# A change to a kernel

A Trainium2 kernel in Tile. Each change is traced through the code before it is run; then its result is given, and at the end why.

## The inputs

From the reference program:

~~~python
D_MODEL = 2048
BATCH = 1
SEQ = 512
DEPTH = 1
HG_HEADS = 8
HG_DK = 128
HG_DV = 128
HG_FDIM = HG_HEADS * HG_DK
HG_WIDTH = HG_HEADS * HG_DV
HG_CHUNK = 64
NSA_HEADS = 16
NSA_KV = 4
NSA_HG = NSA_HEADS // NSA_KV
HEAD_DIM = 128
NSA_WIDTH = NSA_HEADS * HEAD_DIM
NSA_KVW = NSA_KV * HEAD_DIM
CMP_LEN = 32
CMP_STRIDE = 16
CMP_HIDDEN = 512
SEL_LEN = 64
SEL_TOPK = 16
WINDOW = 512
Q_BLOCK = 128
ROPE_THETA = 500000.0
ROT_DIM = HEAD_DIM // 4
EPS = 1e-6
IN_SPLITS = (HG_FDIM, HG_FDIM, HG_WIDTH, HG_WIDTH,
             NSA_WIDTH,
             NSA_KVW, NSA_KVW, NSA_KVW, NSA_KVW, NSA_KVW, NSA_KVW,
             3 * NSA_HEADS, NSA_WIDTH,
             2 * D_MODEL)
IN_COLS = sum(IN_SPLITS)
kernel_name = "hgrn2_nsa_gated_hybrid"
_first_inputs = setup_inputs
_narrow_inputs = setup_inputs
~~~

The reference program's inputs, by name, type and shape:

~~~text
x: float32 [1, 512, 2048]
norm_w: float32 [1, 2048]
w_in: float32 [1, 2048, 15408]
hg_lb_logits: float32 [2, 1024]
hg_norm_w: float32 [1, 128]
cmp_k_pos: float32 [1, 32, 128]
cmp_k_w1: float32 [1, 4096, 512]
cmp_k_b1: float32 [1, 512]
cmp_k_w2: float32 [1, 512, 128]
cmp_v_pos: float32 [1, 32, 128]
cmp_v_w1: float32 [1, 4096, 512]
cmp_v_b1: float32 [1, 512]
cmp_v_w2: float32 [1, 512, 128]
w_branch_hg: float32 [1, 1024, 2048]
w_branch_nsa: float32 [1, 2048, 2048]
w_out: float32 [1, 2048, 2048]
final_norm_w: float32 [2048]
~~~

## The kernel

This version passes the check below. Parts that the changes do not touch are left out, as marked.

~~~python
from contextlib import ExitStack
import numpy as np
import concourse.bass as bass
import concourse.tile as tile
from concourse import mybir
F32 = mybir.dt.float32
F32R = mybir.dt.float32r
U8 = mybir.dt.uint8
AF = mybir.ActivationFunctionType
OP = mybir.AluOpType
AX = mybir.AxisListType
P = 128
S = 512
D = 2048
KD = D // P
NG = 26
HG = 8
GROUPS = 4
HPG = 4
DH = 128
CLEN = 32
CSTR = 16
NC = 31
CH = 512
ROT = 32
THETA = 500000.0
EPS = 1e-6
NEG = -1e30
SCALE = DH ** -0.5
C_HQ, C_HF, C_HI, C_HZ = 0, 1024, 2048, 3072
C_Q = 4096
C_KC, C_VC, C_KS, C_VS, C_KW, C_VW = 6144, 6656, 7168, 7680, 8192, 8704
C_G = 9216
C_Z = 9264
C_M = 11312
LEVELS = (2, 4, 8, 16)
R_LB, R_HGW, R_KB, R_VB, R_KP, R_VP, N_ROWS = 0, 16, 17, 21, 25, 57, 89
N_MASK = len(LEVELS) * 64 + 64 + 128
CF_ID, CF_CAUSAL, CF_CADD, CF_CMUL, CF_COS, CF_SIN, CF_N = 0, 128, 640, 768, 896, 1408, 1920
# ... lines 40 to 65 left out
def body(tc, a, out):
    nc = tc.nc
    w_in = a["w_in"]
    def pool(name, **kw):
        return tc.tile_pool(name=name, bufs=1, **kw)
# ... lines 71 to 73 left out
    wp = top.enter_context(pool("w"))
    pp = top.enter_context(pool("ps", space=bass.MemoryType.PSUM))
    PS = {"pj": 3, "sc": 2, "pt": 2, "po": 1}
    psum = lambda tag: pp.tile([P, S], F32, name=tag, bufs=PS[tag])
    bank = lambda: psum("pj")
    sbank = lambda: psum("sc")
    tbank = lambda: psum("pt")
    turn = {"n": 0}
    def lbank():
        turn["n"] += 1
        return psum(("sc", "pt")[turn["n"] % 2])
    ident = consts.tile([P, P], F32, name="ident")
    cm = consts.tile([P, N_MASK], U8, name="cm")
    sv = consts.tile([P, N_ROWS], F32, name="sv")
    lbt = consts.tile([P, HG], F32, name="lbt")
    omlb = consts.tile([P, HG], F32, name="omlb")
    nomlb = consts.tile([P, HG], F32, name="nomlb")
    ones = consts.tile([P, P], F32R, name="ones")
    epst = consts.tile([P, 1], F32, name="epst")
    ohg_d = dram.tile([HG, P, S], F32, name="ohg_d")
    ons_d = dram.tile([GROUPS * HPG, P, S], F32, name="ons_d")
    gat_d = dram.tile([2, KD, P, S], F32, name="gat_d")
    part_d = dram.tile([KD, P, S], F32, name="part_d")
    z_d = dram.tile([GROUPS * HPG, P, S], F32, name="z_d")
    def load_w(src, k0, nk, *cols, raw=None, hi=None, lo=None, urgent=True):
        wd = sum(n for _, n in cols)
        raw = raw or wp.tile([P, 1024], F32, name="wr", bufs=3)
        hi = hi or wp.tile([P, 1024], F32R, name="wh", bufs=2)
        lo = lo or wp.tile([P, 1024], F32R, name="wl", bufs=2)
        n = nk * wd
        v = lambda t: t[:, :n].rearrange("p (k c) -> p k c", k=nk)
        o = 0
        for c0, w in cols:
            nc.sync.dma_start(v(raw)[:, :, o:o + w],
                              src[k0 * P:(k0 + nk) * P, c0:c0 + w].rearrange("(k p) c -> p k c", p=P))
            o += w
        with tc.high_priority() if urgent else ExitStack():
            nc.scalar.copy(hi[:, :n], raw[:, :n])
            nc.vector.tensor_tensor(lo[:, :n], raw[:, :n], hi[:, :n].bitcast(F32), op=OP.subtract)
        return v(hi), v(lo)
    def split(hi, lo, src):
        nc.scalar.copy(hi, src)
        nc.vector.tensor_tensor(lo, src, hi.bitcast(F32), op=OP.subtract)
    def mm3(acc, lh, ll, rh, rl, start, stop, **kw):
        nc.tensor.matmul(acc, lhsT=lh, rhs=rh, start=start, stop=False, **kw)
        nc.tensor.matmul(acc, lhsT=lh, rhs=rl, start=False, stop=False, **kw)
        nc.tensor.matmul(acc, lhsT=ll, rhs=rh, start=False, stop=stop, **kw)
    def proj_units(acc, src, c0, ncol, xh, xl, nk):
        for k0 in range(0, nk, 8):
            wh, wl = load_w(src, k0, 8, (c0, ncol))
            for k in range(8):
                mm3(acc, wh[:, k], wl[:, k], xh[:, k0 + k], xl[:, k0 + k],
                    k0 + k == 0, k0 + k == nk - 1)
                yield
    def proj_v(vb, cols):
        for k0 in range(0, KD, 4):
            wh, wl = load_w(w_in, k0, 4, *cols)
            for k in range(4):
                for i in range(4):
                    kk = k0 + k
                    ts = slice(i * P, (i + 1) * P)
                    mm3(vb[i // 2][:, (i % 2) * 256:(i % 2) * 256 + 256], xh[:, kk, ts], xl[:, kk, ts],
                        wh[:, k], wl[:, k], kk == 0 and i % 2 == 0, kk == KD - 1, skip_group_check=True)
                    yield
    def merge_gates(n0, n1, pl, tag="mg"):
        for n in range(n0, n1):
            acc = bank()
            yield from proj_units(acc, w_in, C_M + n * P, P, xh, xl, KD)
            st = pl.tile([P, S], F32, name=tag, bufs=2)
            nc.scalar.activation(st, acc, AF.Sigmoid)
            nc.gpsimd.dma_start(gat_d[n // KD, n % KD], st)
    def z_units(n0, n1, pl, tag="mg"):
        for n in range(n0, n1):
            acc = bank()
            yield from proj_units(acc, w_in, C_Z + n * DH, DH, xh, xl, KD)
            st = pl.tile([P, S], F32, name=tag, bufs=2)
            nc.scalar.activation(st, acc, AF.Sigmoid)
            nc.vector.tensor_tensor(st, acc, st, op=OP.mult)
            nc.gpsimd.dma_start(z_d[n], st)
    def sevens(src, c_lo, c_hi, kh, side, chain, keeps, done):
        X, Y = chain
        s1, s2, s5 = keeps
        h = S // 2
        def block(r, c0):
            return src[r * kh * P:(r + 1) * kh * P, c0:c0 + P].rearrange("(k p) c -> p k c", p=P)
        v = lambda t: t[:, :kh * P].rearrange("p (k c) -> p k c", k=kh)
        def load(r, c0, dst=None):
            if dst is None:
                dst = wp.tile([P, 1024], F32, name="wr", bufs=3)
            nc.sync.dma_start(v(dst), block(r, c0))
            return dst
        def add(dst, r, c0):
            nc.gpsimd.dma_start(v(dst), block(r, c0), accum_op=OP.add)
        def parts(raw):
            hi, lo = (wp.tile([P, 1024], F32R, name=n, bufs=2) for n in ("wh", "wl"))
            with tc.high_priority():
                split(hi[:, :kh * P], lo[:, :kh * P], raw[:, :kh * P])
            return v(hi), v(lo)
        def product(acc, p, w, first):
            av = acc.rearrange("p (b t) -> p b t", b=2)
            for k in range(kh):
                x = side(p, k)
                nc.tensor.matmul(av, lhsT=w[0][:, k], rhs=x, start=first and k == 0, stop=False, skip_group_check=True)
                nc.tensor.matmul(av[:, 0], lhsT=w[1][:, k], rhs=x[:, 0], start=False, stop=k == kh - 1,
                                 skip_group_check=True)
                if k % 2:
                    yield
        load(0, c_lo, X)
        A = bank()
        w = parts(X)
        add(X, 0, c_hi)
        load(0, c_hi, Y)
        yield from product(A, 0, w, True)
        nc.scalar.copy(s1, A)
        B = bank()
        w = parts(X)
        add(Y, 1, c_hi)
        add(X, 1, c_hi)
        yield from product(B, 1, w, True)
        nc.scalar.copy(s5, B)
        b22 = load(1, c_hi)
        w, w2 = parts(X), parts(b22)
        add(X, 1, c_lo)
        yield from product(A, 2, w, False)
        nc.scalar.copy(s2, A)
        yield from product(B, 3, w2, False)
        nc.vector.tensor_tensor(s2, B, s2, op=OP.add)
        yield from product(A, 4, parts(Y), False)
        nc.vector.tensor_tensor(s5, A, s5, op=OP.add)
        b21 = load(1, c_lo)
        B = bank()
        yield from product(B, 5, parts(b21), True)
        nc.vector.tensor_tensor(s2[:, :h], s2[:, :h], s2[:, h:], op=OP.add)
        nc.vector.tensor_tensor(s2[:, h:], s5[:, :h], s5[:, h:], op=OP.add)
        nc.vector.tensor_tensor(s1, B, s1, op=OP.add)
        nc.vector.tensor_tensor(s1[:, :h], s1[:, :h], s1[:, h:], op=OP.add)
        yield from product(A, 6, parts(X), False)
        nc.scalar.copy(s5[:, :h], A[:, h:])
        nc.vector.tensor_tensor(s1[:, h:], A[:, :h], s5[:, :h], op=OP.add)
        done(s1, s2)
    def proj_t(*args):
        weave(proj_units(*args), 0)
    def weave(main, n_main, side=(), n_side=0):
        side = iter(side)
        done = 0
        for n, _ in enumerate(main):
            while done * n_main < n * n_side:
                next(side, None)
                done += 1
        for _ in side:
            pass
    xp = ExitStack()
    xpool = xp.enter_context(pool("x"))
    xhl = xpool.tile([P, 2, KD, S], F32R, name="xhl")
    xh, xl = xhl[:, 0], xhl[:, 1]
    gt = xpool.tile([P, 4, 48], F32, name="gt")
    hgp = ExitStack()
    vpool = hgp.enter_context(pool("hgv"))
    xtp = ExitStack()
    xtpool = xtp.enter_context(pool("xt"))
    xt = [xtpool.tile([P, D], F32, name="xt", bufs=4) for _ in range(4)]
    with pool("st_a") as sp:
        wu = []
        def load_x(i):
            for c in (0, D // 2):
                nc.sync.dma_start(xt[i][:, c:c + D // 2], a["x"][0, i * P:(i + 1) * P, c:c + D // 2])
        nwrow = xt[3][0:1, :]
        nc.sync.dma_start(nwrow, a["norm_w"])
        load_x(0)
        nc.scalar.dma_start(ident, a["cf"][:, CF_ID:CF_ID + P])
        nw = sp.tile([P, D], F32, name="nw")
        nc.gpsimd.partition_broadcast(nw, nwrow, channels=P)
        nc.vector.memset(epst, EPS)
        nc.vector.memset(ones.bitcast(F32), 1.0 / P)
        warm = sp.tile([P, 1], F32, name="warm")
        nc.scalar.activation(warm, epst, AF.Sqrt)
        ps = psum("po")
        for _ in range(23):
            nc.tensor.matmul(ps, lhsT=ones, rhs=ones[:, None, :].to_broadcast([P, 4, P]), start=True, stop=True)
        vt = vpool.tile([P, 4, 2, P], F32, name="vt", bufs=2)
        accs = []
        def load_first(k):
            wu.append(load_w(w_in, 4 * k, 4, (C_HI, 256), (C_G, 48), urgent=False,
                             raw=sp.tile([P, 4 * 304], F32, name="wraw", bufs=2),
                             hi=sp.tile([P, 4 * 304], F32R, name="wfh", bufs=4),
                             lo=sp.tile([P, 4 * 304], F32R, name="wfl", bufs=4)))
        def normalise(i):
            x = xt[i]
            ss = sp.tile([P, 2], F32, name="ss", bufs=4)
            h0, h1 = slice(0, D // 2), slice(D // 2, D)
            sq = sp.tile([P, D // 2], F32, name="sq", bufs=1)
            sq2 = sp.tile([P, D // 2], F32, name="sq2", bufs=1)
# ... lines 266 to 268 left out
            for k0 in (8, 12):
                c = slice(k0 * P, (k0 + 4) * P)
                nc.gpsimd.tensor_tensor(x[:, c], x[:, c], nw[:, c], op=OP.mult)
            nc.vector.tensor_tensor(ss[:, :1], ss[:, :1], ss[:, 1:], op=OP.add)
            nc.scalar.activation(ss[:, :1], ss[:, :1], AF.Sqrt, scale=1.0 / D, bias=epst)
            nc.vector.reciprocal(ss[:, :1], ss[:, :1])
            for k0 in range(0, KD, 4):
                c = slice(k0 * P, (k0 + 4) * P)
                if k0 < 8:
                    nc.vector.scalar_tensor_tensor(x[:, c], x[:, c], ss[:, :1], nw[:, c], op0=OP.mult, op1=OP.mult)
                else:
                    nc.vector.tensor_scalar(x[:, c], x[:, c], ss[:, :1], None, op0=OP.mult)
        def transposed(i, k0):
            ts = slice(i * P, (i + 1) * P)
            ps = lbank().rearrange("p (k t) -> p k t", k=4)
            for k in range(4):
                nc.tensor.transpose(ps[:, k], xt[i][:, (k0 + k) * P:(k0 + k + 1) * P], ident)
            split(xh[:, k0:k0 + 4, ts], xl[:, k0:k0 + 4, ts], ps)
        def first(i, k0):
            ts = slice(i * P, (i + 1) * P)
            wh, wl = wu[k0 // 4]
            for k in range(4):
                mm3(accs[i][:, :304], xh[:, k0 + k, ts], xl[:, k0 + k, ts], wh[:, k], wl[:, k],
                    k0 + k == 0, k0 + k == KD - 1)
        normalise(0)
        accs = [psum(t) for t in ("pj", "pj", "pj", "po")]
# ... lines 295 to 302 left out
        rows = sp.tile([N_ROWS, P], F32, name="rows")
        for r0, n, src in ((R_LB, 16, a["hg_lb_logits"].rearrange("o (r c) -> (o r) c", c=P)),
                           (R_HGW, 1, a["hg_norm_w"]),
                           (R_KB, 4, a["cmp_k_b1"].rearrange("o (r c) -> (o r) c", c=P)),
                           (R_VB, 4, a["cmp_v_b1"].rearrange("o (r c) -> (o r) c", c=P)),
                           (R_KP, CLEN, a["cmp_k_pos"][0]),
                           (R_VP, CLEN, a["cmp_v_pos"][0])):
            nc.sync.dma_start(rows[r0:r0 + n, :], src)
        cmf = sp.tile([P, N_MASK], F32, name="cmf")
        nc.sync.dma_start(cmf, a["cm"])
        for i in range(1, 4):
            normalise(i)
            for k0 in range(0, KD, 4):
                transposed(i, k0)
                first(i, k0)
        for i in range(4):
            nc.scalar.copy(vt[:, i].rearrange("p e c -> p (e c)"), accs[i][:, :256])
        for i in range(4):
            nc.scalar.activation(gt[:, i], accs[i][:, 256:304], AF.Sigmoid)
        nc.gpsimd.tensor_copy(cm, cmf)
        ps = lbank()
        nc.tensor.transpose(ps[:, :N_ROWS], rows, ident[:N_ROWS, :N_ROWS])
        nc.vector.tensor_copy(sv, ps[:, :N_ROWS])
        m = sp.tile([P, HG], F32, name="lm")
        e = sp.tile([P, 2, HG], F32, name="le")
# ... lines 328 to 331 left out
        nc.scalar.activation(e, e, AF.Exp)
        nc.vector.tensor_tensor(m, e[:, 0], e[:, 1], op=OP.add)
        nc.vector.reciprocal(m, m)
        nc.vector.tensor_tensor(lbt, e[:, 0], m, op=OP.mult)
        nc.vector.tensor_scalar(omlb, lbt, -1.0, 1.0, op0=OP.mult, op1=OP.add)
        nc.vector.tensor_scalar(nomlb, omlb, -1.0, None, op0=OP.mult)
    vts = {0: vt}
    def values(pr):
        vb = [bank() for _ in range(2)]
        yield from proj_v(vb, ((C_HI + pr * 256, 256),))
        v = vts[pr] = vpool.tile([P, 4, 2, P], F32, name="vt", bufs=2)
        for n in range(2):
            nc.scalar.copy(v[:, 2 * n:2 * n + 2].rearrange("p j e c -> p (j e c)"), vb[n])
    with pool("mg") as mp:
        sx = mp.tile([P, 2, 4, 8, 256], F32R, name="sx")
        H = D // 2
        def sums():
            for t in range(2):
                b = xt[2 + t]
                nc.vector.tensor_tensor(b[:, H:], b[:, H:], b[:, :H], op=OP.subtract)
            for t in range(2):
                b, u = xt[2 + t], xt[t]
                nc.vector.tensor_tensor(b[:, :H], u[:, :H], b[:, :H], op=OP.subtract)
            for t in range(2):
                b, u = xt[2 + t], xt[t]
                nc.vector.scalar_tensor_tensor(u[:, :H], u[:, :H], -1.0, b[:, H:], op0=OP.mult, op1=OP.subtract)
            for t in range(2):
                u = xt[t]
                nc.vector.scalar_tensor_tensor(u[:, H:], u[:, H:], -1.0, u[:, :H], op0=OP.mult, op1=OP.subtract)
            for n, (i0, c0) in enumerate(((2, H), (0, 0), (0, H), (2, 0))):
                for t in range(2):
                    for k0 in (0, 4):
                        ps = lbank().rearrange("p (k t) -> p k t", k=4)
                        for k in range(4):
                            c = c0 + (k0 + k) * P
                            nc.tensor.transpose(ps[:, k], xt[i0 + t][:, c:c + P], ident)
                        ts = slice(t * P, (t + 1) * P)
                        split(sx[:, 0, n, k0:k0 + 4, ts], sx[:, 1, n, k0:k0 + 4, ts], ps)
                        yield
        weave(values(1), 64, sums(), 16)
        def xside(p, k):
            if p in (1, 2, 3, 4):
                return sx[:, :, p - 1, k]
            k, t = {0: (k, 0), 5: (8 + k, 0), 6: (8 + k, 1)}[p]
            return xhl[:, :, k, t * 256:(t + 1) * 256]
        kept = xtpool.tile([P, 4, S], F32, name="xt", bufs=4)
        for n in range(0, NG, 2):
            w = xtpool.tile([P, 2, 1024], F32, name="xt", bufs=4)
            s2 = mp.tile([P, S], F32, name="s2", bufs=2)
            m = n // 2 % 2
            def gates(lo, hi):
                for o, v, sign in ((0, lo, 1.0), (1, hi, -1.0)):
                    nc.scalar.activation(v, v, AF.Sigmoid, scale=sign)
                    nc.gpsimd.dma_start(gat_d[(n + o) // KD, (n + o) % KD], v)
            for _ in sevens(w_in, C_M + n * P, C_M + (n + 1) * P, 8, xside, (w[:, 0], w[:, 1]),
                            (kept[:, m], s2, kept[:, 2 + m]), gates):
                pass
    xtp.close()
    with pool("hg") as hp:
        hgw = sv[:, R_HGW:R_HGW + 1]
        heads = {}
        odd = lambda v: v.rearrange("p j (n two) -> p j n two", two=2)[:, :, :, 1]
        tiles = lambda v: v.rearrange("p (j t) -> p j t", j=4)
        def hg_proj(head):
            pr, e = divmod(head, 2)
            if pr > 1 and not e:
                yield from values(pr)
            pq = bank()
            yield from proj_units(pq, w_in, C_HQ + head * P, P, xh, xl, KD)
            qf = hp.tile([P, 4, 192], F32, name="qf", bufs=2)
            nc.scalar.copy(qf[:, :, 0:P], tiles(pq))
            pz = bank()
            yield from proj_units(pz, w_in, C_HZ + head * P, P, xh, xl, KD)
            pf = bank()
            yield from proj_units(pf, w_in, C_HF + head * P, P, xh, xl, KD)
            sg = hp.tile([P, S], F32, name="sg", bufs=2)
            zs = hp.tile([P, S], F32, name="zs", bufs=2)
            nc.scalar.activation(zs, pz, AF.Sigmoid)
            nc.scalar.activation(sg, pf, AF.Sigmoid)
            nc.vector.tensor_tensor(zs, pz, zs, op=OP.mult)
            heads[head] = sg, qf, zs
        def hg_core(head):
            sg, qf, zs = heads[head]
            vt, e = vts[head // 2], head % 2
            q = qf[:, :, 0:P]
            kt = hp.tile([P, S], F32, name="kt", bufs=2)
            pre = hp.tile([P, S], F32, name="pre", bufs=2)
            suf = hp.tile([P, S], F32, name="suf", bufs=2)
            nc.vector.tensor_scalar(kt, sg, nomlb[:, head:head + 1], omlb[:, head:head + 1],
                                    op0=OP.mult, op1=OP.add)
            nc.vector.tensor_scalar(pre, sg, omlb[:, head:head + 1], lbt[:, head:head + 1],
# ... lines 423 to 425 left out
            ad = hp.tile([P, 4, P], F32, name="ad", bufs=2)
# ... lines 427 to 430 left out
            def grow(h):
                w = h // 2
                half = lambda v: v.rearrange("p (n two w) -> p n two w", two=2, w=w)
                pv, fv = half(pre), half(suf)
                whole = lambda v: v[:, :, w - 1:w].to_broadcast([P, S // h, w])
                nc.gpsimd.tensor_tensor(fv[:, :, 0], fv[:, :, 0], whole(pv[:, :, 1]), op=OP.mult)
                nc.vector.tensor_tensor(pv[:, :, 1], pv[:, :, 1], whole(pv[:, :, 0]), op=OP.mult)
            def decayed(h):
                grow(h)
                half = lambda v: v.rearrange("p (n two h) -> p n two h", two=2, h=h)
                up = lambda v: v.rearrange("p j (m two h) -> p j m two h", two=2, h=h)[:, :, :, 1]
                qk = hp.tile([P, S], F32, name="qk", bufs=3)
                nc.gpsimd.tensor_tensor(half(qk)[:, :, 0], half(kt)[:, :, 0], half(suf)[:, :, 0], op=OP.mult)
                nc.vector.tensor_tensor(up(tiles(qk)), up(q), up(tiles(pre)), op=OP.mult)
                return qk
# ... lines 446 to 485 left out
            kd = hp.tile([P, 3 * P], F32, name="kd", bufs=2)
            qd = hp.tile([P, 3, P], F32, name="qd", bufs=2)
# ... lines 488 to 498 left out
            kn = hp.tile([P, 3 * P], F32, name="kn", bufs=2)
# ... lines 500 to 503 left out
            st = hp.tile([P, 3, P], F32, name="st", bufs=2)
# ... lines 505 to 515 left out
            for j in range(4):
                c = slice(j * P, (j + 1) * P)
                nc.tensor.matmul(po[:, c], lhsT=vt[:, j, e], rhs=ad[:, j], start=True, stop=j == 0)
                if j:
                    nc.tensor.matmul(po[:, c], lhsT=st[:, j - 1], rhs=qd[:, j - 1], start=False, stop=True)
            ow = hp.tile([P, S], F32, name="ow", bufs=2)
            ob = hp.tile([P, S], F32, name="ob", bufs=2)
            nc.scalar.activation(ob, po, AF.Square)
            nc.scalar.copy(ow, po)
            sh = hp.tile([P, S], F32R, name="sh", bufs=1)
            sl = hp.tile([P, S], F32R, name="sl", bufs=1)
            split(sh, sl, ob)
            yield
            yield
            pm = lbank()
            nc.tensor.matmul(pm, lhsT=ones, rhs=sh, start=True, stop=False)
            nc.tensor.matmul(pm, lhsT=ones, rhs=sl, start=False, stop=True)
            nc.scalar.activation(ob, pm, AF.Sqrt, bias=epst)
            nc.vector.reciprocal(ob, ob)
            nc.vector.scalar_tensor_tensor(ow, ow, hgw, ob, op0=OP.mult, op1=OP.mult)
            nc.vector.tensor_tensor(ow, ow, zs, op=OP.mult)
            nc.gpsimd.dma_start(ohg_d[head], ow)
        weave(hg_proj(0), 0)
        for head in range(HG - 1):
            weave(hg_proj(head + 1), 112 if head in (3, 5) else 48, hg_core(head), 17)
        weave(z_units(0, 3, hp), 48, hg_core(HG - 1), 17)
    hgp.close()
    nsa = ExitStack()
    ap = nsa.enter_context(pool("nsa"))
    cf = ap.tile([P, CF_COS - CF_CAUSAL], F32, name="cf")
    rope = ap.tile([ROT, 2 * S], F32, name="rope")
# ... lines 547 to 549 left out
    kcz = [ap.tile([P, GROUPS, 224], F32R, name=n) for n in ("kczh", "kczl")]
    vc_d = dram.tile([124, DH], F32, name="vc_d")
    def roped(ap, acc, dst):
        sh = ap.tile([ROT, S], F32, name="rsh", bufs=1)
        nc.scalar.copy(dst, acc)
        nc.vector.stream_shuffle(sh, dst[:ROT], mask=list(range(16, 32)) + list(range(16)))
        nc.gpsimd.tensor_tensor(sh, sh, sin, op=OP.mult)
        nc.vector.tensor_tensor(dst[:ROT], dst[:ROT], cos, op=OP.mult)
        nc.vector.tensor_tensor(dst[:ROT], dst[:ROT], sh, op=OP.add)
    with pool("cp") as cp:
        raws = []
        for c0 in (C_KC, C_VC):
            raw = cp.tile([P, GROUPS, S], F32, name="craw", bufs=2)
            raws.append(raw)
            for g in range(GROUPS):
                acc = bank()
                proj_t(acc, w_in, c0 + g * DH, DH, xh, xl, KD)
                if c0 == C_KC:
                    roped(cp, acc, raw[:, g])
                else:
                    nc.scalar.copy(raw[:, g], acc)
        og = [cp.tile([P, HG, S], F32R, name=n) for n in ("ogh", "ogl")]
        for h in range(0, HG, 2):
            raw = wp.tile([P, 1024], F32, name="wr", bufs=3)
            nc.sync.dma_start(raw.rearrange("p (h s) -> p h s", h=2), ohg_d[h:h + 2].rearrange("h p s -> p h s"))
            f = lambda t: t[:, h:h + 2].rearrange("p h s -> p (h s)")
            split(f(og[0]), f(og[1]), raw)
        def y_hg():
            for c in range(KD):
                acc = bank()
                yield from proj_units(acc, a["w_branch_hg"], c * P, P, og[0], og[1], HG)
                g = cp.tile([P, S], F32, name="mg", bufs=2)
                nc.scalar.dma_start(g, gat_d[0, c])
                nc.vector.tensor_tensor(g, acc, g, op=OP.mult)
                nc.gpsimd.dma_start(part_d[c], g)
        def both():
            yield from z_units(3, 8, cp)
            yield from y_hg()
        fill = both()
        for b in range(2):
            nc.vector.memset(kcz[b].bitcast(F32), 0.0)
        for b, (w1, w2, pos0, b0) in enumerate(((a["cmp_k_w1"], a["cmp_k_w2"], R_KP, R_KB),
                                                (a["cmp_v_w1"], a["cmp_v_w2"], R_VP, R_VB))):
            w2t = cp.tile([P, 4, DH], F32, name="w2t")
            nc.scalar.dma_start(w2t, w2.rearrange("(n p) c -> p n c", p=P))
            view = raws[b].rearrange("p g (c b) -> p b g c", b=CSTR)
            acc = sbank()
            for l0 in range(0, CLEN, 8):
                fr = cp.tile([P, 8, GROUPS, NC], F32, name="fr", bufs=1)
                fh = cp.tile([P, 8, GROUPS * NC], F32R, name="fh", bufs=2)
                fl = cp.tile([P, 8, GROUPS * NC], F32R, name="fl", bufs=2)
                sh, b1 = divmod(l0, CSTR)
                nc.vector.tensor_tensor(fr, view[:, b1:b1 + 8, :, sh:sh + NC],
                                        sv[:, pos0 + l0:pos0 + l0 + 8, None, None].to_broadcast([P, 8, GROUPS, NC]),
                                        op=OP.add)
                split(fh.rearrange("p l c -> p (l c)"), fl.rearrange("p l c -> p (l c)"),
                      fr.rearrange("p l g c -> p (l g c)"))
                for l in range(0, 8, 2):
                    for _ in range(6 + l // 2 % 2):
                        next(fill, None)
                    wh, wl = load_w(w1, l0 + l, 2, (0, CH), hi=cp.tile([P, 1024], F32R, name="ch", bufs=2),
                                    lo=cp.tile([P, 1024], F32R, name="cl", bufs=2))
                    for n in range(2):
                        mm3(acc[:124], fh[:, l + n], fl[:, l + n], wh[:, n], wl[:, n],
                            l0 + l + n == 0, l0 + l + n == CLEN - 1)
            hs = cp.tile([124, CH], F32, name="hs")
            nc.scalar.copy(hs, acc[:124])
            ps = tbank()
            for n in range(4):
                nc.tensor.transpose(ps[:, n * 124:(n + 1) * 124], hs[:, n * P:(n + 1) * P], ident[:124, :124])
            ht = cp.tile([P, 4, 124], F32, name="ht")
            for n in range(4):
# ... lines 622 to 624 left out
            if b == 0:
                for n in range(4):
                    nc.tensor.matmul(ps[:, :124], lhsT=w2t[:, n], rhs=ht[:, n], start=n == 0, stop=n == 3)
                pv = ps[:, :124].rearrange("p (g c) -> p g c", g=GROUPS)
                split(kcz[0][:, :, 96:96 + NC], kcz[1][:, :, 96:96 + NC], pv)
            else:
                for n in range(4):
                    nc.tensor.matmul(ps[:124, :DH], lhsT=ht[:, n], rhs=w2t[:, n], start=n == 0, stop=n == 3)
                vs = cp.tile([124, DH], F32, name="vs")
                nc.scalar.copy(vs, ps[:124, :DH])
                nc.gpsimd.dma_start(vc_d, vs)
        for _ in fill:
            pass
    ap = nsa.enter_context(pool("at"))
# ... lines 639 to 641 left out
    def nsa_proj(g):
        vb = [bank() for _ in range(2)]
        yield from proj_v(vb, ((C_VS + g * DH, DH), (C_VW + g * DH, DH)))
        vh = ap.tile([P, 4, 2, DH], F32R, name="vh", bufs=2)
        vl = ap.tile([P, 4, 2, DH], F32R, name="vl", bufs=2)
        for n in range(2):
            f = lambda t: t[:, 2 * n:2 * n + 2].rearrange("p j e c -> p (j e c)")
            split(f(vh), f(vl), vb[n])
        q = []
        for h in range(HPG):
            acc = bank()
            yield from proj_units(acc, w_in, C_Q + (g * HPG + h) * DH, DH, xh, xl, KD)
            raw = ap.tile([P, S], F32, name="raw", bufs=2)
            roped(ap, acc, raw)
            qh = ap.tile([P, S], F32R, name="qh", bufs=4)
            ql = ap.tile([P, S], F32R, name="ql", bufs=4)
            split(qh, ql, raw)
            q.append((qh, ql))
        kh = ap.tile([P, 2, S], F32R, name="kh", bufs=1)
        kl = ap.tile([P, 2, S], F32R, name="kl", bufs=1)
        for b, c0 in enumerate((C_KS, C_KW)):
            acc = bank()
            yield from proj_units(acc, w_in, c0 + g * DH, DH, xh, xl, KD)
            raw = ap.tile([P, S], F32, name="raw", bufs=2)
            roped(ap, acc, raw)
            split(kh[:, b], kl[:, b], raw)
        groups[g] = vh, vl, q, kh, kl
    def nsa_core(g):
        vh, vl, q, kh, kl = groups[g]
        vcz = [ap.tile([P, HPG, DH], F32R, name=n) for n in ("vczh", "vczl")]
        raw = ap.tile([P, S], F32, name="raw", bufs=2)
# ... lines 673 to 680 left out
        cs = ap.tile([P, S], F32, name="pc", bufs=1)
# ... lines 682 to 689 left out
        pc = ap.tile([P, S], F32, name="pc", bufs=1)
        st = ap.tile([P, 16], F32, name="cst", bufs=2)
# ... lines 692 to 703 left out
        ph = ap.tile([P, S], F32R, name="pch", bufs=1)
        pl = ap.tile([P, S], F32R, name="pcl", bufs=1)
        def cmp_t():
            ps = tbank()
            for i in range(4):
                nc.tensor.transpose(ps[:, i * P:(i + 1) * P], pc[:, i * P:(i + 1) * P], ident)
            split(ph, pl, ps)
        yield
        p3h = ap.tile([P, 2, HPG, P], F32R, name="p3h")
        p3l = ap.tile([P, 2, HPG, P], F32R, name="p3l")
        o3 = ap.tile([P, HPG, P], F32, name="o3")
        for h in range(HPG):
            qh, ql = q[h]
            sc = {}
            for i in (3, 2, 1, 0):
                n = (i + 1) * P
                qs = slice(i * P, n)
                s = sc[i] = ap.tile([P, 2, n], F32, name=f"s{i}", bufs=1)
                mx = ap.tile([P, 2], F32, name="mx", bufs=4)
                sm = ap.tile([P, 2], F32, name="sm", bufs=4)
# ... lines 724 to 752 left out
            pend = None
            def pv_mm(parts, hi, lo, last):
                for n, (j, b) in enumerate(parts):
                    w = slice(n * (4 - j) * P, (n + 1) * (4 - j) * P)
                    mm3(po[:, j * P:], vh[:, j, b], vl[:, j, b], hi[:, w], lo[:, w], False, last)
            for parts in (((3, 0), (3, 1)), ((2, 0), (2, 1)), ((1, 0),), ((0, 0),), ((1, 1),), ((0, 1),)):
# ... lines 759 to 767 left out
                else:
                    hi = ap.tile([P, o], F32R, name=f"pth{o}", bufs=o // 256)
                    lo = ap.tile([P, o], F32R, name=f"ptl{o}", bufs=o // 256)
                    split(hi, lo, ps[:, :o])
                    if pend:
                        pv_mm(*pend, False)
                    pend = (parts, hi, lo)
                yield
            pv_mm(*pend, True)
            ow = ap.tile([P, 384], F32, name="ow", bufs=2)
            nc.vector.tensor_copy(ow, po[:, :384])
            nc.scalar.copy(o3[:, h], po[:, 384:])
            nc.gpsimd.dma_start(ons_d[g * HPG + h][:, :384], ow)
            yield
        ps = sbank()
        for b in range(2):
            f = lambda t: t[:, b].rearrange("p h q -> p (h q)")
            mm3(ps, vh[:, 3, b], vl[:, 3, b], f(p3h), f(p3l), b == 0, b == 1)
        f = lambda t: t.rearrange("p h q -> p (h q)")
        nc.vector.tensor_tensor(f(o3), ps, f(o3), op=OP.add)
        nc.gpsimd.dma_start(ons_d[g * HPG:(g + 1) * HPG, :, 384:].rearrange("h p q -> p h q"), o3)
        yield
    weave(nsa_proj(0), 0)
    for g in range(GROUPS - 1):
        weave(nsa_proj(g + 1), 156, nsa_core(g), 48)
    weave(z_units(8, 16, ap, "raw"), 112, nsa_core(GROUPS - 1), 48)
    nsa.close()
    with pool("br") as bp:
        on = [bp.tile([P, 16, S], F32R, name=n) for n in ("onh", "onl")]
        fill = merge_gates(NG, 32, bp)
        for _ in range(20):
            next(fill)
        for h in range(0, 16, 2):
            raw, zr = (bp.tile([P, 1024], F32, name=n, bufs=3) for n in ("raw", "zr"))
            for d, src in ((raw, ons_d), (zr, z_d)):
                nc.sync.dma_start(d.rearrange("p (h s) -> p h s", h=2), src[h:h + 2].rearrange("h p s -> p h s"))
            nc.vector.tensor_tensor(raw, raw, zr, op=OP.mult)
            f = lambda t: t[:, h:h + 2].rearrange("p h s -> p (h s)")
            split(f(on[0]), f(on[1]), raw)
            for _ in range(8):
                next(fill, None)
        for _ in fill:
            pass
        mhl = xpool.tile([P, 2, KD, S], F32R, name="xhl")
        mh, ml = mhl[:, 0], mhl[:, 1]
        for c in range(KD):
            gg = bp.tile([P, 2, S], F32, name="gg", bufs=2)
            nc.scalar.dma_start(gg[:, 0], gat_d[1, c])
            nc.scalar.dma_start(gg[:, 1], part_d[c])
            pn = bank()
            proj_t(pn, a["w_branch_nsa"], c * P, P, on[0], on[1], 16)
            nc.vector.tensor_tensor(gg[:, 0], pn, gg[:, 0], op=OP.mult)
            nc.vector.tensor_tensor(gg[:, 0], gg[:, 0], gg[:, 1], op=OP.add)
            split(mh[:, c], ml[:, c], gg[:, 0])
    with pool("f") as fp:
        ht = fp.tile([P, 4, D], F32, name="hf")
        fw = fp.tile([P, D], F32, name="fw")
# ... lines 825 to 827 left out
        sums = fp.tile([P, 4, 5], F32, name="sums")
        rst = fp.tile([P, 4], F32, name="rst")
        def done(i, n, acc, c0=0, w=S, part=None):
            c = slice(n * S + c0, n * S + c0 + w)
            part = n if part is None else part
            nc.vector.tensor_tensor(ht[:, i, c], acc, ht[:, i, c], op=OP.add)
            sq = fp.tile([P, S], F32, name="sqf", bufs=2)
            nc.scalar.activation(sq[:, :w], ht[:, i, c], AF.Square, accum_out=sums[:, i, part:part + 1])
            if n < 3:
                nc.vector.tensor_tensor(ht[:, i, c], ht[:, i, c], fw[:, c], op=OP.mult)
        FINAL = (("pj", "pj", "pj", "po"), ("sc", "sc", "pt", "pt"))
# ... lines 839 to 849 left out
        whl = lambda n: fp.tile([P, 1024], F32R, name=n, bufs=8)
# ... lines 851 to 874 left out
_INS = ["x", "norm_w", "w_in", "hg_lb_logits", "hg_norm_w", "cmp_k_pos", "cmp_k_w1", "cmp_k_b1", "cmp_k_w2",
        "cmp_v_pos", "cmp_v_w1", "cmp_v_b1", "cmp_v_w2", "w_branch_hg", "w_branch_nsa", "w_out", "final_norm_w"]
def build(inputs):
# ... lines 878 to 883 left out
    for name, v in data.items():
        arrays[f"in_{name}_dram"] = v
        args[name] = nc.dram_tensor(f"in_{name}_dram", v.shape, mybir.dt.from_np(v.dtype),
# ... lines 887 to 889 left out
    out = nc.dram_tensor("out_0_dram", (1, S, D), F32, kind="ExternalOutput").ap()
# ... lines 891 to 893 left out
def kernel(**inputs):
    from concourse.bass_utils import run_bass_kernel_spmd as _run
    nc, arrays = build(inputs)
    r = _run(nc, [arrays], core_ids=[0])
    return r.results[0]["out_0_dram"]
~~~

## The check

Each version is built for the chip and then run in the instruction-level simulator with its race detector on. The run must end, and the outputs must be finite and agree with the reference within bounds. A version can fail by a data race, a semaphore race, a deadlock, NaN or inf, wrong values, a read of memory that it has not written, or a refusal by the build. The simulator fills memory that was never written with NaN and refuses most reads of bytes that still belong to an earlier tile. Tile gives a tile its slot at its first write; tiles of one tag take their slots in the order in which the code first writes them, while other ready work may be reordered; a deadlock over slots is found when the kernel is built.

## Change 1, to the kernel above

~~~diff
--- before.py
+++ after.py
@@ -13,7 +13,7 @@
 S = 512
 D = 2048
 KD = D // P
-NG = 26
+NG = 24
 HG = 8
 GROUPS = 4
 HPG = 4
@@ -98,8 +98,9 @@
     def load_w(src, k0, nk, *cols, raw=None, hi=None, lo=None, urgent=True):
         wd = sum(n for _, n in cols)
         raw = raw or wp.tile([P, 1024], F32, name="wr", bufs=3)
-        hi = hi or wp.tile([P, 1024], F32R, name="wh", bufs=2)
-        lo = lo or wp.tile([P, 1024], F32R, name="wl", bufs=2)
+        if hi is None:
+            hl = wp.tile([P, 2, 1024], F32R, name="whl", bufs=2)
+            hi, lo = hl[:, 0], hl[:, 1]
         n = nk * wd
         v = lambda t: t[:, :n].rearrange("p (k c) -> p k c", k=nk)
         o = 0
@@ -150,66 +151,79 @@
             nc.scalar.activation(st, acc, AF.Sigmoid)
             nc.vector.tensor_tensor(st, acc, st, op=OP.mult)
             nc.gpsimd.dma_start(z_d[n], st)
-    def sevens(src, c_lo, c_hi, kh, side, chain, keeps, done):
-        X, Y = chain
+    def sevens(src, c0, cw, kh, side, raws, parts, keeps, accs, done, nat=False):
         s1, s2, s5 = keeps
         h = S // 2
-        def block(r, c0):
-            return src[r * kh * P:(r + 1) * kh * P, c0:c0 + P].rearrange("(k p) c -> p k c", p=P)
-        v = lambda t: t[:, :kh * P].rearrange("p (k c) -> p k c", k=kh)
-        def load(r, c0, dst=None):
-            if dst is None:
-                dst = wp.tile([P, 1024], F32, name="wr", bufs=3)
-            nc.sync.dma_start(v(dst), block(r, c0))
-            return dst
-        def add(dst, r, c0):
-            nc.gpsimd.dma_start(v(dst), block(r, c0), accum_op=OP.add)
-        def parts(raw):
-            hi, lo = (wp.tile([P, 1024], F32R, name=n, bufs=2) for n in ("wh", "wl"))
+        nk = 1024 // cw
+        def load(r, j):
+            dst = raws().rearrange("p (k b c) -> p k b c", b=2, c=cw)
+            k0 = (r * kh + j * nk) * P
+            nc.sync.dma_start(dst.rearrange("p k b c -> p k (b c)"),
+                              src[k0:k0 + nk * P, c0:c0 + 2 * cw].rearrange("(k p) c -> p k c", p=P))
+            return dst[:, :, 0], dst[:, :, 1]
+        def add(dst, more):
             with tc.high_priority():
-                split(hi[:, :kh * P], lo[:, :kh * P], raw[:, :kh * P])
-            return v(hi), v(lo)
-        def product(acc, p, w, first):
-            av = acc.rearrange("p (b t) -> p b t", b=2)
-            for k in range(kh):
-                x = side(p, k)
-                nc.tensor.matmul(av, lhsT=w[0][:, k], rhs=x, start=first and k == 0, stop=False, skip_group_check=True)
-                nc.tensor.matmul(av[:, 0], lhsT=w[1][:, k], rhs=x[:, 0], start=False, stop=k == kh - 1,
-                                 skip_group_check=True)
-                if k % 2:
+                nc.vector.tensor_tensor(dst, dst, more, op=OP.add)
+        def product(acc, p, j, raw, first, last=True):
+            hl = parts().rearrange("p b (k c) -> p b k c", c=cw)
+            with tc.high_priority():
+                split(hl[:, 0], hl[:, 1], raw)
+            for k in range(nk):
+                x = side(p, j * nk + k)
+                start, stop = first and j + k == 0, last and j + k == kh - 1
+                for t, a_ in enumerate(acc):
+                    av = a_.rearrange("p (b t) -> p b t", b=2)
+                    ts = slice(t * P, (t + 1) * P)
+                    l0, l1, r = (x[:, 0, ts], x[:, 1, ts], hl[:, :, k]) if nat else (hl[:, 0, k], hl[:, 1, k], x)
+                    nc.tensor.matmul(av, lhsT=l0, rhs=r, start=start, stop=False, skip_group_check=True)
+                    nc.tensor.matmul(av[:, 0], lhsT=l1, rhs=r[:, 0], start=False, stop=stop, skip_group_check=True)
+                if nat or k % 2:
                     yield
-        load(0, c_lo, X)
-        A = bank()
-        w = parts(X)
-        add(X, 0, c_hi)
-        load(0, c_hi, Y)
-        yield from product(A, 0, w, True)
-        nc.scalar.copy(s1, A)
-        B = bank()
-        w = parts(X)
-        add(Y, 1, c_hi)
-        add(X, 1, c_hi)
-        yield from product(B, 1, w, True)
-        nc.scalar.copy(s5, B)
-        b22 = load(1, c_hi)
-        w, w2 = parts(X), parts(b22)
-        add(X, 1, c_lo)
-        yield from product(A, 2, w, False)
-        nc.scalar.copy(s2, A)
-        yield from product(B, 3, w2, False)
-        nc.vector.tensor_tensor(s2, B, s2, op=OP.add)
-        yield from product(A, 4, parts(Y), False)
-        nc.vector.tensor_tensor(s5, A, s5, op=OP.add)
-        b21 = load(1, c_lo)
-        B = bank()
-        yield from product(B, 5, parts(b21), True)
-        nc.vector.tensor_tensor(s2[:, :h], s2[:, :h], s2[:, h:], op=OP.add)
-        nc.vector.tensor_tensor(s2[:, h:], s5[:, :h], s5[:, h:], op=OP.add)
-        nc.vector.tensor_tensor(s1, B, s1, op=OP.add)
-        nc.vector.tensor_tensor(s1[:, :h], s1[:, :h], s1[:, h:], op=OP.add)
-        yield from product(A, 6, parts(X), False)
-        nc.scalar.copy(s5[:, :h], A[:, h:])
-        nc.vector.tensor_tensor(s1[:, h:], A[:, :h], s5[:, :h], op=OP.add)
+        def keep(s, acc):
+            for d, v in zip(s, acc):
+                nc.scalar.copy(d, v)
+        def total(s, acc):
+            for d, v in zip(s, acc):
+                nc.vector.tensor_tensor(d, v, d, op=OP.add)
+        def fold(dst, b, src):
+            for d, v in zip(dst, src):
+                nc.vector.tensor_tensor(d[:, b * h:(b + 1) * h], v[:, :h], v[:, h:], op=OP.add)
+        J = range(kh // nk)
+        U = [load(0, j) for j in J]
+        A = accs()
+        for j in J:
+            yield from product(A, 0, j, U[j][0], True)
+        keep(s1, A)
+        B = accs()
+        for j in J:
+            add(*U[j])
+            yield from product(B, 1, j, U[j][0], True)
+        keep(s5, B)
+        W = [load(1, j) for j in J]
+        for j in J:
+            add(U[j][0], W[j][1])
+            add(U[j][1], W[j][1])
+            yield from product(A, 2, j, U[j][0], False)
+        keep(s2, A)
+        for j in J:
+            yield from product(B, 3, j, W[j][1], False)
+        total(s2, B)
+        for j in J:
+            yield from product(A, 4, j, U[j][1], False)
+        total(s5, A)
+        B = accs()
+        for j in J:
+            add(U[j][0], W[j][0])
+            yield from product(B, 5, j, W[j][0], True)
+        fold(s2, 0, s2)
+        fold(s2, 1, s5)
+        total(s1, B)
+        fold(s1, 0, s1)
+        for j in J:
+            yield from product(A, 6, j, U[j][0], False)
+        for d, v, e in zip(s5, A, s1):
+            nc.scalar.copy(d[:, :h], v[:, h:])
+            nc.vector.tensor_tensor(e[:, h:], v[:, :h], d[:, :h], op=OP.add)
         done(s1, s2)
     def proj_t(*args):
         weave(proj_units(*args), 0)
@@ -227,8 +241,6 @@
     xhl = xpool.tile([P, 2, KD, S], F32R, name="xhl")
     xh, xl = xhl[:, 0], xhl[:, 1]
     gt = xpool.tile([P, 4, 48], F32, name="gt")
-    hgp = ExitStack()
-    vpool = hgp.enter_context(pool("hgv"))
     xtp = ExitStack()
     xtpool = xtp.enter_context(pool("xt"))
     xt = [xtpool.tile([P, D], F32, name="xt", bufs=4) for _ in range(4)]
@@ -250,7 +262,7 @@
         ps = psum("po")
         for _ in range(23):
             nc.tensor.matmul(ps, lhsT=ones, rhs=ones[:, None, :].to_broadcast([P, 4, P]), start=True, stop=True)
-        vt = vpool.tile([P, 4, 2, P], F32, name="vt", bufs=2)
+        vt = xpool.tile([P, 4, 2, P], F32, name="vt0")
         accs = []
         def load_first(k):
             wu.append(load_w(w_in, 4 * k, 4, (C_HI, 256), (C_G, 48), urgent=False,
@@ -336,12 +348,6 @@
         nc.vector.tensor_scalar(omlb, lbt, -1.0, 1.0, op0=OP.mult, op1=OP.add)
         nc.vector.tensor_scalar(nomlb, omlb, -1.0, None, op0=OP.mult)
     vts = {0: vt}
-    def values(pr):
-        vb = [bank() for _ in range(2)]
-        yield from proj_v(vb, ((C_HI + pr * 256, 256),))
-        v = vts[pr] = vpool.tile([P, 4, 2, P], F32, name="vt", bufs=2)
-        for n in range(2):
-            nc.scalar.copy(v[:, 2 * n:2 * n + 2].rearrange("p j e c -> p (j e c)"), vb[n])
     with pool("mg") as mp:
         sx = mp.tile([P, 2, 4, 8, 256], F32R, name="sx")
         H = D // 2
@@ -368,33 +374,49 @@
                         ts = slice(t * P, (t + 1) * P)
                         split(sx[:, 0, n, k0:k0 + 4, ts], sx[:, 1, n, k0:k0 + 4, ts], ps)
                         yield
-        weave(values(1), 64, sums(), 16)
+        weave(z_units(0, 3, mp, "s5"), 48, sums(), 16)
         def xside(p, k):
             if p in (1, 2, 3, 4):
                 return sx[:, :, p - 1, k]
             k, t = {0: (k, 0), 5: (8 + k, 0), 6: (8 + k, 1)}[p]
             return xhl[:, :, k, t * 256:(t + 1) * 256]
-        kept = xtpool.tile([P, 4, S], F32, name="xt", bufs=4)
+        raws = lambda: xtpool.tile([P, D], F32, name="xt", bufs=4)
+        n_part = [0]
+        def parts():
+            n_part[0] += 1
+            if n_part[0] % 3:
+                return wp.tile([P, 2, 1024], F32R, name="whl", bufs=2)
+            return mp.tile([P, 2, 1024], F32R, name="eh")
+        fill = z_units(3, 5, mp, "s5")
         for n in range(0, NG, 2):
-            w = xtpool.tile([P, 2, 1024], F32, name="xt", bufs=4)
-            s2 = mp.tile([P, S], F32, name="s2", bufs=2)
-            m = n // 2 % 2
+            two = wp.tile([P, 2, S], F32, name="wr", bufs=3)
+            keeps = [two[:, 0]], [two[:, 1]], [mp.tile([P, S], F32, name="s5", bufs=2)]
             def gates(lo, hi):
-                for o, v, sign in ((0, lo, 1.0), (1, hi, -1.0)):
+                for o, v, sign in ((0, lo[0], 1.0), (1, hi[0], -1.0)):
                     nc.scalar.activation(v, v, AF.Sigmoid, scale=sign)
                     nc.gpsimd.dma_start(gat_d[(n + o) // KD, (n + o) % KD], v)
-            for _ in sevens(w_in, C_M + n * P, C_M + (n + 1) * P, 8, xside, (w[:, 0], w[:, 1]),
-                            (kept[:, m], s2, kept[:, 2 + m]), gates):
+            for _ in sevens(w_in, C_M + n * P, P, 8, xside, raws, parts, keeps, lambda: [lbank()], gates):
                 pass
+            if n in (8, 16):
+                for _ in range(17):
+                    next(fill, None)
     xtp.close()
+    hgp = ExitStack()
+    vpool = hgp.enter_context(pool("hgv"))
     with pool("hg") as hp:
         hgw = sv[:, R_HGW:R_HGW + 1]
         heads = {}
+        def values(pr):
+            vb = [bank() for _ in range(2)]
+            yield from proj_v(vb, ((C_HI + pr * 256, 256),))
+            v = vts[pr] = vpool.tile([P, 4, 2, P], F32, name="vt", bufs=2)
+            for n in range(2):
+                nc.scalar.copy(v[:, 2 * n:2 * n + 2].rearrange("p j e c -> p (j e c)"), vb[n])
         odd = lambda v: v.rearrange("p j (n two) -> p j n two", two=2)[:, :, :, 1]
         tiles = lambda v: v.rearrange("p (j t) -> p j t", j=4)
         def hg_proj(head):
             pr, e = divmod(head, 2)
-            if pr > 1 and not e:
+            if pr and not e:
                 yield from values(pr)
             pq = bank()
             yield from proj_units(pq, w_in, C_HQ + head * P, P, xh, xl, KD)
@@ -537,8 +559,8 @@
             nc.gpsimd.dma_start(ohg_d[head], ow)
         weave(hg_proj(0), 0)
         for head in range(HG - 1):
-            weave(hg_proj(head + 1), 112 if head in (3, 5) else 48, hg_core(head), 17)
-        weave(z_units(0, 3, hp), 48, hg_core(HG - 1), 17)
+            weave(hg_proj(head + 1), 112 if head % 2 else 48, hg_core(head), 17)
+        weave(z_units(5, 8, hp), 48, hg_core(HG - 1), 17)
     hgp.close()
     nsa = ExitStack()
     ap = nsa.enter_context(pool("nsa"))
@@ -583,7 +605,7 @@
                 nc.vector.tensor_tensor(g, acc, g, op=OP.mult)
                 nc.gpsimd.dma_start(part_d[c], g)
         def both():
-            yield from z_units(3, 8, cp)
+            yield from z_units(8, 10, cp)
             yield from y_hg()
         fill = both()
         for b in range(2):
@@ -605,14 +627,14 @@
                 split(fh.rearrange("p l c -> p (l c)"), fl.rearrange("p l c -> p (l c)"),
                       fr.rearrange("p l g c -> p (l g c)"))
                 for l in range(0, 8, 2):
-                    for _ in range(6 + l // 2 % 2):
+                    for _ in range(5):
                         next(fill, None)
                     wh, wl = load_w(w1, l0 + l, 2, (0, CH), hi=cp.tile([P, 1024], F32R, name="ch", bufs=2),
                                     lo=cp.tile([P, 1024], F32R, name="cl", bufs=2))
                     for n in range(2):
                         mm3(acc[:124], fh[:, l + n], fl[:, l + n], wh[:, n], wl[:, n],
                             l0 + l + n == 0, l0 + l + n == CLEN - 1)
-            hs = cp.tile([124, CH], F32, name="hs")
+            hs = cp.tile([124, CH], F32, name="rsh", bufs=1)
             nc.scalar.copy(hs, acc[:124])
             ps = tbank()
             for n in range(4):
@@ -790,11 +812,14 @@
     weave(nsa_proj(0), 0)
     for g in range(GROUPS - 1):
         weave(nsa_proj(g + 1), 156, nsa_core(g), 48)
-    weave(z_units(8, 16, ap, "raw"), 112, nsa_core(GROUPS - 1), 48)
+    def last():
+        yield from z_units(10, 16, ap, "raw")
+        yield from merge_gates(NG, NG + 2, ap, "raw")
+    weave(last(), 112, nsa_core(GROUPS - 1), 48)
     nsa.close()
     with pool("br") as bp:
         on = [bp.tile([P, 16, S], F32R, name=n) for n in ("onh", "onl")]
-        fill = merge_gates(NG, 32, bp)
+        fill = merge_gates(NG + 2, 32, bp)
         for _ in range(20):
             next(fill)
         for h in range(0, 16, 2):
~~~

### Trace

1. Hunks in order.
- `NG` 26→24: gate pairs 0..23 go through `sevens`.
- `load_w`: tags `wh`/`wl` (2×4 KiB each) become `whl` [P,2,1024], bufs 2.
- `sevens` rewritten: raw tiles hold both columns, VectorE adds replace accumulating DMAs, and accumulators come from `accs()`.
- `vt` pair 0 moves to `xpool` as `vt0`; `hgv` opens after `xtp.close()`; `values` moves into `hg`.
- Merge phase: z units 0..4 run here, keeps use `wr` and `s5`, raws use `xt`, parts use `whl`/`eh`, accumulators use `lbank`.
- Weave counts; z ranges 5..8, 8..10, 10..16; `hs` takes tag `rsh`; gates 24,25 go in `last()`, 26..31 in `br`.

2. Coverage of DRAM tiles. z: 0-2, 3-4, 5-7, 8-9, 10-15, so all 16 are written before `br` reads `z_d`. Gates: 0-23 from pairs, 24,25 from `merge_gates(NG, NG + 2, ap, "raw")`, then 26-31. `gat_d[0, c]`, read in `y_hg`, needs 0..15, all from pairs. NG is even, so no pair is split and the sign -1 stays on odd columns only. Complete.

3. `load_w` callers. Of the printed calls, `load_first` and the `w1` load pass both `hi` and `lo`; all others pass neither, so `if hi is None` sets both. `hl[:, 0]` is [P,1024], and `[:, :n]` on it is as before. Closed.

4. Shapes in `sevens`. cw=128, kh=8, so nk=8 and `J` is one trip, j=0. `load(0,0)`: the xt tile has 2048 = 8·2·128 elements; source rows 0..1023, 256 columns at C_M+n·128, viewed [P,8,256]; the destination view is [P,8,256]. `load(1,0)`: rows 1024..2047. Both `[:, :, 0]` and `[:, :, 1]` are [P,8,128] with row step 256. `hl[:, 0]` is [P,8,128] too, so `split` matches. In `product`, `hl[:, 0, k]` is [P,128] and x is [P,2,256], output [P,2,256]; the low part goes to `av[:, 0]`. The `nat` tuple is evaluated only when nat is true. `start` at k=0 when first, `stop` at k=7.

5. Algebra against the old form. Old: p0 b11; p1 b11+b12; p2 b11+b12+b22; p3 b22; p4 b12+b22; p5 b21; p6 all four. New: p0 U0; `add(*U[j])` gives b11+b12 for p1; `add(U[j][0], W[j][1])` gives p2's operand and `add(U[j][1], W[j][1])` gives p4's; p3 W1; p5 W0; p6 after `add(U[j][0], W[j][0])`. U1 is still plain b12 when added into U0, because its own add comes later. Copies: s1=A after p0, s5=B after p1, s2=A after p2, s2+=B after p3, s5+=A after p4, s1+=B' after p5. `fold(s2, 0, s2)` precedes `fold(s2, 1, s5)`, so the upper half is read before being overwritten. The end uses s5[:h] as staging after s5 was folded. Same values.

6. PSUM. Do three `lbank()` calls per pair exhaust two slots per tag? Pair 0: A=sc, B=pt, B'=sc, with A still open: two sc slots, enough. Pair 1: A=pt, B=sc, B'=pt; B takes a released sc slot. p2 on A has `start` false: the Trainium skill's PSUM page says a matmul without `first_mm` accumulates where the bit is set, and p0 set the whole 512 columns. Nothing else starts in that bank, as each tile pads to one. z units use `pj`. `total` reads one PSUM input and one SBUF input, and writes SBUF: legal.

7. Suspended generator. `fill` gives 16 yields per unit; 17 at n=8 leaves unit 4 after k=0, with one `whl` tile having seven readers yet to come, emitted at n=16. Meanwhile pairs 10..16 take `whl` tiles. Can slots lock? The held tile's remaining matmuls need only xh/xl, its own data, and its open pj bank; none waits on a later `whl` tile. So its slot can always be freed by ready work, and the other slot keeps cycling. No cycle forms. At n=16: 15 yields finish unit 4, the next call runs its sigmoid and store, and the last returns None. z 4 is completed before `xtp.close()`.

8. Other slots. `two` is the only long-lived `wr` tile per pair; three slots remain enough beside one raw. `xt`: two tiles per pair of four slots; the first raws wait for the transposes of the old x tiles, all emitted in `sums()` earlier. `s5`: two slots, each released after the pair or the z store. `eh`: one slot, used every third product, released by its matmuls, which come before its next use. No circular wait.

9. Values. head+1=2,4,6 calls `values(1..3)`; 64+48=112 matches `head % 2`. `vts[0]` is `vt0` in the still-open x pool. The third vt tile waits on readers of heads 2,3, emitted before. cp: 32+128=160 yields against 32 loads ×5. `last()`: 96+32=128, as 128 before.

10. `rsh` for `hs`: same 2048 bytes, same pool; the rope users come before. b=1 waits for b=0's four transposes only.

11. Space, limit about 208 KiB per partition. Base: consts 512+448+384+96+512+32=1984; wp 12288+16384=28672; x 65536+768+4096=70400; total 101056.
- mg: +32768 (xt)+65536 (sx)+8192 (eh)+4096 (s5)=211648, about 1,200 free.
- cp: +14336 (cf, rope, kcz), then craw 16384, rsh 2048, og 32768, mg 4096, w2t 2048, fr 3968, fh/fl 15872, ch/cl 16384, ht 1984, vs 512 =96064; total 211456, about 1,400 free. Without reusing `rsh`, 2048 more would not fit.
- br: +65536+4096+24576+8192=203456.
- f: ht 32768, fw 8192, sums/rst 128, sqf 4096; if two names use `whl(n)`, 65536; about 211776. More tiles may stand in the omitted lines, so this total cannot be formed.
- at: visible tiles near 92.4 KB above 115392, about 5 KB free.

The printed sums fit. What remains is the 4096 bytes of `vt0` persisting into `at` and `f`.

12. Races: removed accumulating DMAs had their ordering by tile tracking; the VectorE adds on U0 after `split` reads it are tracked likewise, since all accesses go through tiles. High priority does not drop dependencies.

13. Weighing: no fault found. The riskiest new access is the held `whl` slot across pairs 10..16, closed by the independence of its remaining matmuls in `proj_units`. The residual danger is a refusal for space in phases with omitted tiles. The forecast is a pass.

Verdict before the run: it passes the check (chance of passing: 80 in 100).

### Result

The version passed the check. It also gave the right result on a Trainium2 chip.

## Why change 1 passed

A near version produced NaN or inf:

~~~text
NonfiniteError: z_d_78 has 65536 nan elements, 50%
~~~

From that version to this one:

~~~diff
--- before.py
+++ after.py
@@ -399,6 +399,6 @@
                 pass
             if n in (8, 16):
-                for _ in range(16):
-                    next(fill)
+                for _ in range(17):
+                    next(fill, None)
     xtp.close()
     hgp = ExitStack()
~~~

The easiest place to break was the end of `fill = z_units(3, 5, mp, "s5")`. A `z_units` unit yields 16 times. Its sigmoid, multiply and `nc.gpsimd.dma_start(z_d[n], st)` stand after the last yield, so they are emitted only when the generator is resumed once more.

With `for _ in range(17)`, the calls at `n == 8` take unit 3's 16 yields, then emit its tail and reach unit 4's first yield. At `n == 16`, 15 calls reach unit 4's last yield, the next emits its store and ends the generator, and `next(fill, None)` absorbs the rest.

The near version made 16 + 16 = 32 calls, exactly the 32 yields. It stopped at unit 4's last yield, so `z_d[4]` was never written. The message's 65536 elements are one 128 × 512 tile. The 50% fits the two-head load `src[h:h+2]` at h = 4, which covers heads 4 and 5. That this load raised the error is likely, since the message names only `z_d`.

The deciding rule, that code after a last yield needs one more resume, comes from the code. That memory never written is filled with NaN, which a read of `z_d` here then meets, is the simulator's rule.

The trace in hindsight. The forecast was right. Step 7 decided it: "15 yields finish unit 4, the next call runs its sigmoid and store" is exactly what the near version lacked. Step 2 listed z tiles 3-4 as written and needed that count.

Step 7 has one false count: "seven readers yet to come". Seven `mm3` calls remain on that `whl` tile, and each issues three matmuls that read it, so 21 do. The slot argument stands.

The byte totals for mg, cp and br recount correctly. Step 11's total for `f` rested on left-out lines, and step 3's "all others pass neither" leaves them out. The pass settles the space doubt and the slot doubt of step 13, whose closing named the held slot as riskiest, not the store after the last yield.

To carry over. When a generator of work is advanced by a fixed number of `next` calls and not drained afterwards, count yields plus the resume that emits the code after the last yield. Check that every DRAM tile it should store is stored before its reader.
